# A change to a kernel

A Trainium2 kernel in raw Bass. Each change is traced through the code before it is run; then its result is given, and at the end why.

## The inputs

From the reference program:

~~~python
D_MODEL = 1024
BATCH = 1
SEQ = 512
DEPTH = 1
PLE_DIM = 256
M_HEADS = 4
M_HEAD_DIM = 128
M_WIDTH = M_HEADS * M_HEAD_DIM
M_CHUNK = 64
A_HEADS = 8
A_KV_GROUPS = 2
A_HEAD_DIM = 64
A_WIDTH = A_HEADS * A_HEAD_DIM
KV_WIDTH = A_KV_GROUPS * A_HEAD_DIM
CMP_BLOCK = 32
CMP_STRIDE = 16
CMP_HIDDEN = 128
SEL_BLOCK = 64
N_SELECT = 16
WINDOW = 512
A_Q_BLOCK = 32
ALIBI_MAX = 8.0
MIX_WIDTH = M_WIDTH + A_WIDTH
IN_WIDTH = 4 * M_WIDTH + 2 * M_HEADS + A_WIDTH + 6 * KV_WIDTH + 3 * A_HEADS
D_FF = 2048
CONV_WIDTH = 3
EPS = 1e-6
NEG = -1e30
BIG = 1e30
DEPTH_2 = 2
GRID_W = 64
N_META = 16
HEAD_DIM = 64
ATTN_HEADS = 8
ATTN_KV_HEADS = 2
ATTN_GROUP = ATTN_HEADS // ATTN_KV_HEADS
ATTN_WIDTH = ATTN_HEADS * HEAD_DIM
ATTN_KV_WIDTH = ATTN_KV_HEADS * HEAD_DIM
NA_HEADS = 8
NA_WIDTH = NA_HEADS * HEAD_DIM
NA_KH_MAX = 8
NA_KW = 16
Q_BLOCK = 128
ROPE_THETA = 10000.0
IN_COLS = ATTN_WIDTH * 2 + ATTN_KV_WIDTH * 2 + NA_WIDTH * 4 + D_MODEL * 2
_drawn_inputs = setup_inputs
def setup_inputs(seed=0):
    out = dict(first_inputs(seed))
    for name, value in second_inputs(seed + 1).items():
        if name != "x":
            out[name + "_2"] = value
    return out
def setup_inputs(seed=0):
    import zlib
    import numpy as np
    out = dict(_drawn_inputs(seed))
    spreads = {}
    factors = {'mlstm_norm_g': 3.014,
     'cmp_pos_k': 8.0,
     'cmp_pos_v': 8.0,
     'conv_b': 6.287,
     'ple_norm_g': 7.346,
     'norm_g_2': 6.982,
     'q_norm_g_2': 8.0,
     'k_norm_g_2': 8.0,
     'na_rpb_2': 8.0}
    for name, (base, spread) in spreads.items():
        noise = np.random.default_rng([zlib.crc32(name.encode()), seed]).standard_normal(out[name].shape)
        drawn = base * np.exp(spread * noise) if base else spread * noise
        out[name] = __import__('jax').numpy.asarray(drawn.astype(out[name].dtype))
    for name, factor in factors.items():
        out[name] = (out[name] * factor).astype(out[name].dtype)
    return out
~~~

## The kernel

This version passes the check below. Parts that the changes do not touch are left out, as marked.

~~~python
import math
from contextlib import ExitStack
import concourse.bass as bass
import numpy as np
from concourse import mybir
F32, F32R, BF16 = mybir.dt.float32, mybir.dt.float32r, mybir.dt.bfloat16
ALU, ACT, AX = mybir.AluOpType, mybir.ActivationFunctionType, mybir.AxisListType
P = 128
S, D = 512, 1024
KT, TT = D // P, S // P
EPS, NEG = 1e-6, -1e30
PLE, FF = 256, 2048
MH, MD = 4, 128
AH, AG, AD = 8, 2, 64
# ... lines 15 to 25 left out
META = 16
# ... lines 27 to 82 left out
    at, out = 0, {}
# ... lines 84 to 87 left out
class Tally:
    def step(self, *operands, **options):
        return self
    matmul = transpose = activation = dma_start = then_inc = wait_ge = memset = step
    tensor_tensor = tensor_scalar = scalar_tensor_tensor = tensor_copy = reciprocal = step
    reduce_max = reduce_sum = tensor_tensor_scan = tensor_tensor_reduce = step
class Queue:
# ... lines 95 to 99 left out
    def wait_ge(self, sem, value):
        if self.passed.get(sem.name, 0) < value:
            self.e.wait_ge(sem, value)
            self.passed[sem.name] = value
    def close(self, stage):
        self.ends[stage] = self.latest
class Signal:
    def __init__(self, sem, queue, step=1, stream=False):
        self.sem, self.queue, self.step, self.stream = sem, queue, step, stream
# ... lines 109 to 111 left out
    def __call__(self, *event):
# ... lines 113 to 118 left out
        return self.sem, self.step
    def at(self, *event):
        return self.sem, self.value[event] if self.counted else self.value.get(event, self.step)
# ... lines 122 to 126 left out
    def at(self, *event):
        for s in self.signals:
            if s.has(*event):
                return s.at(*event)
        assert not self.signals[0].counted, event
        return self.signals[0].at(*event)
# ... lines 133 to 144 left out
def program(nc, A):
    ctx = ExitStack()
    with ctx:
        def semaphore(name):
            return ctx.enter_context(nc.semaphore(name))
        PE, AC, DV, PO, SP = queues = [Queue(e, n) for e, n in (
            (nc.tensor, "pe"), (nc.scalar, "act"), (nc.vector, "dve"), (nc.gpsimd, "pool"), (nc.sync, "sp"))]
        compute = (PE, AC, DV, PO)
        signals, rings = [], []
        def signal(queue, name, **how):
            signals.append(Signal(semaphore(name), queue, **how))
            return signals[-1]
# ... lines 157 to 161 left out
        def fence(queue, stage, of=compute):
            for other in of:
                if other.ends.get(stage):
                    queue.wait_ge(*other.ends[stage])
# ... lines 166 to 184 left out
        UNIT = 2048
        RING, AHEAD = 3, 2
        raw_at = [region(4 * UNIT) for _ in range(RING)]
        raw = [place(f"w_raw{i}", [P, UNIT], F32, raw_at[i])[0] for i in range(RING)]
        wlo = [place(f"w_lo{i}", [P, UNIT], F32R, raw_at[i])[0] for i in range(RING)]
        whi = [fixed(f"w_hi{i}", [P, UNIT], F32R) for i in range(RING)]
# ... lines 191 to 196 left out
        own_pair, own_head = small_consts[:, 6:6 + AH], small_consts[:, 6 + AH:6 + 2 * AH]
# ... lines 198 to 378 left out
        for p_ in range(2):
# ... lines 380 to 384 left out
        for l in range(2):
# ... lines 386 to 393 left out
            first_unit["mixed", l] = len(units)
# ... lines 395 to 398 left out
                plan(A["w_o_na_2"][l, :, :], 0, 4, [(c, c + 256)])
# ... lines 400 to 406 stand in the diff
        evac = Either(evac_a, evac_d, x_added, h_low_d)
        next_unit, unit_end, bank_of = {}, {}, {}
        emptied_with = {("cmp2", n): ("cmp", n) for n in range(2)}
        def unit_landed(u):
            pieces = units[u][0]
            return w_landed[u % RING].at(u, len(pieces) - 1 if pieces[0][0] is not None else 1)
        def unit_view(t, u):
            _, kts, n, _ = units[u]
            return t[u % RING][:, 0:kts * n].rearrange("p (k n) -> p k n", k=kts)
        def pe_unit():
            u = next_unit[PE]
            next_unit[PE] += 1
            if not units[u][3]:
                PE.wait_ge(*unit_landed(u))
                return unit_view(raw, u), None, u
            PE.wait_ge(*w_high.at(u))
            PE.wait_ge(*w_low.at(u))
            return unit_view(whi, u), unit_view(wlo, u), u
        def ac_split():
            u = next_unit[AC]
            next_unit[AC] += 1
            if u < len(units) and units[u][3]:
# ... lines 429 to 442 stand in the diff
                u = next_unit[SP]
                next_unit[SP] += 1
                if u >= RING:
                    SP.wait_ge(*product.at(*unit_end.get(u - RING, ())))
                pieces, kts, n, _ = units[u]
                i = u % RING
                dst = unit_view(raw, u)
                for j, (at, width, src) in enumerate(pieces):
# ... lines 451 to 507 left out
        def ac_copy(dst, src, key, scale=None):
# ... lines 509 to 511 left out
        def dv_copy(dst, src, key, scale=None):
# ... lines 513 to 517 left out
        def ac_features_steps(keys, dsts, n, scale=None):
            for j, key in enumerate(keys):
                if j == len(keys) - 1:
                    ac_split()
                if j % 2 == 0:
                    ac_copy(dest(dsts[j], n), feature_view(bank_of[key], n), key, scale(j) if callable(scale) else scale)
# ... lines 524 to 536 stand in the diff
            for t, (t0, tn) in enumerate(tiles):
                b = pe_bank(dense, *name, t)
                pe_tokens(act, t0, tn, w, 0, cn, bank[0:tn, b, 0:cn]).then_inc(*product(*name, t))
                if t == len(tiles) - 1:
                    unit_end[w[2]] = (*name, t)
                yield
        def ac_tokens_steps(name, tiles, dst_of, func=None, cn=256):
            for t, (t0, tn) in enumerate(tiles):
                if t == len(tiles) - 1:
# ... lines 546 to 551 left out
                elif t % 2 == 0:
                    ac_copy(dst, src, (*name, t))
# ... lines 554 to 567 stand in the diff
                for n, stage_ in enumerate(stages):
                    if 0 <= step - n < len(items):
                        stage_(items[step - n])
        def drain(steps):
            for _ in steps:
                pass
        def all_of(*parts):
            for p_ in parts:
                yield from p_
        def first_steps(steps, n):
            for _ in range(n):
                yield next(steps)
        def filled(items, fill, total, *stages_, apart=False):
# ... lines 581 to 593 left out
            drain(fill)
# ... lines 595 to 602 left out
        ones_set, small_in = signal(PO, "ones_set"), landing("small_in")
# ... lines 604 to 614 left out
        def ac_residual_steps(name, n, squares_free=None, acc_free=None):
            for k in range(KT):
                if k % 2:
                    ac_split()
                if squares_free:
# ... lines 620 to 628 left out
                    else:
                        if k > 2:
# ... lines 631 to 641 stand in the diff
                DV.wait_ge(*squared.at(name, 0))
            else:
                DV.wait_ge(*square_sum.at(name, k - 1))
            DV.e.tensor_tensor(acc[:, 0:n], acc[:, 0:n], sq[k % 2][:, 0:n], ALU.add).then_inc(*square_sum(name, k))
# ... lines 646 to 651 stand in the diff
# ... lines 652 to 658 left out
        def pe_sums(name, n):
            PE.wait_ge(*square_sum.at(name, KT - 1))
            PE.wait_ge(*ones_set.at())
            for t, (t0, tn) in enumerate(tok_tiles(n)):
# ... lines 663 to 689 left out
        def dv_norm(name, gain, n, before=None):
# ... lines 691 to 706 left out
        def ac_norm(name, n, before=None):
# ... lines 708 to 725 left out
        def sp_x_in():
# ... lines 727 to 731 left out
            SP.e.dma_start(prm[:, :], A["params"][:, :]).then_inc(*small_in("params"))
            for name, dst in (("rot", rot[:, :]), ("spread", spread[:, :]), ("qscale", qscale), ("hsel", hsel),
                              ("own_pair", own_pair), ("own_head", own_head)):
                sp_table(name, dst, small_in)
            sp_fetch(3)
        def po_x_in():
# ... lines 738 to 745 stand in the diff
# ... lines 746 to 750 left out
            AC.wait_ge(*small_in.at("own_head"))
            ac_split()
        def pe_x_in():
# ... lines 754 to 764 left out
            PE.wait_ge(*small_in.at("own_head"))
            PE.wait_ge(*x_copied.at(2 * TT - 1))
            pe_row("ln1", S)
        def dv_x_in():
# ... lines 769 to 773 left out
            DV.wait_ge(*small_in.at("own_head"))
            DV.wait_ge(*x_squared.at(TT - 1))
# ... lines 776 to 781 stand in the diff
# ... lines 782 to 787 left out
        cmp_zero, block_made = signal(PO, "cmp_zero"), signal(DV, "block_made")
        hid_a, hid_d, cmp_made = signal(AC, "hid_a"), signal(DV, "hid_d"), signal(PE, "cmp_made")
        v_turned = signal(PE, "v_turned")
        H1 = h_of("ln1")
        tiles1 = [(t * P, P) for t in range(TT)]
        def sp_project1():
# ... lines 794 to 802 left out
            for n, w2 in enumerate(("cmp_k_w2", "cmp_v_w2")):
                for p_ in range(2):
                    SP.e.dma_start(cw2[:, n, p_ * AD:p_ * AD + AD], A[w2][:, :]).then_inc(*cw2_in(n, p_))
# ... lines 806 to 828 left out
        def pe_project1():
            pe_gates()
            for a in range(2):
                drain(pe_features_steps(dense_1, [("mq", 2 * a + j) for j in range(2)], S, H1))
            pe_rows()
            for a in range(2):
                drain(pe_features_steps(dense_1, [("mk", 2 * a + j) for j in range(2)], S, H1))
            for a in range(2):
                drain(pe_tokens_steps(dense_1, ("mv", a), tiles1, H1))
# ... lines 838 to 840 left out
        def ac_project1():
# ... lines 842 to 847 left out
            AC.e.activation(gr["f"], bank[32:32 + MH, b, 0:S], ACT.Identity,
                            bias=param("gate_b", 1, 1, slice(0, MH))).then_inc(*gate_in())
# ... lines 850 to 854 left out
            AC.e.activation(gr["a"], gr["a"], ACT.Ln, bias=ones[0:MH, 0:1]).then_inc(*row_exp("ln"))
            for a in range(2):
                drain(ac_features_steps([("mq", 2 * a + j) for j in range(2)], [mqT[:, 2 * a + j, :] for j in range(2)], S,
# ... lines 858 to 860 left out
            for a in range(2):
                drain(ac_features_steps([("mk", 2 * a + j) for j in range(2)], [mkT[:, 2 * a + j, :] for j in range(2)], S))
# ... lines 863 to 868 stand in the diff
# ... lines 869 to 884 left out
            for a in range(2):
                drain(dv_features_steps([("mq", 2 * a + j) for j in range(2)], [mqT[:, 2 * a + j, :] for j in range(2)], S,
                                        scale=MD ** -0.5))
            DV.wait_ge(*rows_turned.at())
            DV.e.tensor_copy(col4[:, 0:2, :, :].rearrange("p a t h -> p (a t h)"),
                             bank[:, bank_of["rows turned",], 0:2 * TT * MH]).then_inc(*evac_d("rows turned"))
            for a in range(2):
                drain(dv_features_steps([("mk", 2 * a + j) for j in range(2)], [mkT[:, 2 * a + j, :] for j in range(2)], S))
            for a in range(2):
# ... lines 894 to 905 stand in the diff
# ... lines 906 to 912 left out
            for h in range(MH + 1):
                for s in range(TT):
                    if h < MH:
# ... lines 916 to 966 left out
        def dv_mlstm_steps():
# ... lines 968 to 998 left out
            DV.wait_ge(*hm_squared.at(MH * TT - 1))
# ... lines 1000 to 1005 left out
            for t in range(TT):
                g = mo[:, t, :].rearrange("p (h d) -> p h d", h=MH)
                DV.e.scalar_tensor_tensor(g, g, 1.0, hm_v[:, t, :, :], ALU.add, ALU.mult).then_inc(*den_step("gated", t))
# ... lines 1009 to 1022 stand in the diff
                PE.wait_ge(*block_made.at(n))
                b = pe_bank(dense_1, "hid", n, 1)
                for p_ in range(2):
                    w1, _, u = pe_unit()
                    for j in range(16):
                        jj = 16 * p_ + j
                        ins = PE.e.matmul(bank[:, b, 0:2 * NC], w1[:, j, :], block[:, jj, :], start=jj == 0, stop=jj == CB - 1)
                    ins.then_inc(*product("hid", n, p_))
                    unit_end[u] = ("hid", n, p_)
                    if p_ == 0:
# ... lines 1033 to 1045 left out
        def ac_compress_steps():
            for n in range(2):
# ... lines 1048 to 1057 left out
                AC.e.activation(h3, h3, ACT.Tanh, scale=math.sqrt(2 / math.pi)).then_inc(*hid_a(n, "tanh"))
                yield
                AC.wait_ge(*cmp_made.at(n))
                if n == 0:
                    for g in range(AG):
                        rows = slice(g * AD, (g + 1) * AD)
                        ins = AC.e.activation(kcT[rows, 0:NC], bank[rows, bank_of[("cmp", "cmp2")[g], n], 0:NC], ACT.Copy)
                else:
# ... lines 1066 to 1068 left out
        def dv_compress_steps():
            for n in range(2):
                for j in range(2):
                    DV.wait_ge(*evac.at("kv", j))
                DV.wait_ge(*cmp_zero.at("block"))
# ... lines 1074 to 1076 left out
                for g in range(AG):
                    rows = slice(g * AD, (g + 1) * AD)
                    ins = DV.e.tensor_tensor(block[rows, :, g * NC:(g + 1) * NC], bass_windows(kvT[rows, n, :]),
# ... lines 1080 to 1086 stand in the diff
                DV.e.tensor_tensor(h3, h3, hx, ALU.mult).then_inc(*hid_d(n, "cube"))
                yield
                DV.wait_ge(*hid_a.at(n, "tanh"))
# ... lines 1090 to 1103 stand in the diff
                          compress, compress):
                next(steps)
                yield
            for q in queries:
                drain(q)
        def mo_at(a):
            return lambda t: (mo[:, t, 256 * a:256 * a + 256], lambda x: x)
        def aq_keys(a):
            return [("aq", 2 * a + j) for j in range(2)]
        kv_keys = [("kv", j) for j in range(2)]
        def pe_rest_steps():
# ... lines 1115 to 1117 left out
            compress = pe_compress_steps()
            yield from rest_order(compress, [pe_features_steps(dense_1, aq_keys(a), S, H1) for a in range(2)])
            for n in range(2):
# ... lines 1121 to 1124 left out
                if n == 0:
                    drain(compress)
# ... lines 1127 to 1136 left out
        def ac_rest_steps():
# ... lines 1138 to 1140 left out
            compress = ac_compress_steps()
# ... lines 1142 to 1144 left out
            for n in range(2):
                ac_copy(kvT[:, 2 + n, :], bank[:, bank_of["ksw", n], 0:S], ("ksw", n))
                yield
                if n == 0:
                    drain(compress)
# ... lines 1150 to 1156 left out
                yield
# ... lines 1158 to 1163 stand in the diff
            yield from rest_order(compress, [dv_features_steps(aq_keys(a), [aqT[:, 2 * a + j, :] for j in range(2)], S,
                                                               scale=lambda j, a=a: qscale[:, 2 * a + j:2 * a + j + 1])
                                             for a in range(2)])
            for n in range(2):
# ... lines 1168 to 1189 stand in the diff
                next(rest, None)
            drain(rest)
        def pe_mlstm():
            mlstm_with(pe_mlstm_steps(), pe_rest_steps())
            PE.close("mlstm")
        def ac_mlstm():
            mlstm_with(ac_mlstm_steps(), ac_rest_steps())
            AC.close("mlstm")
        def dv_mlstm():
            mlstm_with(dv_mlstm_steps(), dv_rest_steps())
            DV.close("mlstm")
        def po_mlstm():
            for k in (KT - 3, KT - 2, KT - 1):
                PO.wait_ge(*h_high.at("ln1", k))
# ... lines 1204 to 1210 stand in the diff
        slots_1 = [item for item in items_1 for _ in range(1 if item[1] else 2)]
        slot_1, number_1 = {}, {item: i for i, item in enumerate(items_1)}
        for i, item in enumerate(slots_1):
# ... lines 1214 to 1286 left out
        def pe_nsa_turn(item):
            t, br, h = item
            s, p_ = slot_1[item], pr_s[number_1[item] % 3]
# ... lines 1290 to 1372 left out
        def pe_mlstm_out_steps():
# ... lines 1374 to 1379 left out
            yield from pe_residual_steps(dense_n, "mix m", h_of("m"), 4, S)
        def ac_mlstm_out_steps():
# ... lines 1382 to 1389 left out
            yield from ac_residual_steps("mix m", S)
        def dv_mlstm_out_steps():
# ... lines 1392 to 1405 stand in the diff
            PE.close("nsa")
        def ac_nsa():
            fence(AC, "mlstm")
            filled(items_1, ac_mlstm_out_steps(), 12, ac_nsa_score, ac_nsa_turn, ac_nsa_value, apart=True)
            AC.close("nsa")
        def dv_nsa():
            fence(DV, "mlstm")
            filled(items_1, dv_mlstm_out_steps(), 12, dv_nsa_score, dv_nsa_turn, dv_nsa_value, apart=True)
# ... lines 1414 to 1420 stand in the diff
            fence(PE, "nsa")
# ... lines 1422 to 1429 left out
            drain(pe_residual_steps(dense_4, "ln2", A_in, 4, S))
            PE.close("mix_out")
        def ac_mix_out():
# ... lines 1433 to 1436 left out
            drain(ac_residual_steps("ln2", S, squares_free="ln1"))
            AC.close("mix_out")
        def dv_mix_out():
            fence(DV, "nsa")
            for k in range(4):
                DV.wait_ge(*product.at("a", k))
                DV.wait_ge(*h_high.at("a", k))
                DV.e.tensor_tensor(H_lo[:, 4 + k, 0:S], bank[:, bank_of["a", k], :], H_hi[:, 4 + k, 0:S].bitcast(F32),
# ... lines 1445 to 1453 stand in the diff
        H2 = h_of("ln2")
        def g_of(p_):
            return G_hi, G_lo, lambda k: (g_high.at(KT * p_ + k), g_low.at(KT * p_ + k))
        def gate_key(c):
            return ("gate", c) if c else ("val", c)
        def sp_ffn():
            sp_fetch(first_unit["ffn"] + RING)
            fence(SP, "mix_out")
            SP.e.dma_start(p_rows[:, :, :], A["p"].rearrange("(t q) d -> q t d", q=P)).then_inc(*p_in("p"))
            SP.e.dma_start(meta[:, :], A["meta"][:, :]).then_inc(*p_in("meta"))
            for n, name in enumerate(("na_first", "na_inner", "na_last")):
                sp_table(name, masks[:, n, :], masks_in)
        def pe_ffn():
# ... lines 1467 to 1469 left out
            for p_ in range(2):
# ... lines 1471 to 1479 left out
                drain(pe_residual_steps(dense_4, "ple" if p_ else "half", g_of(p_), KT, S))
        def ac_ffn():
# ... lines 1482 to 1500 left out
            for p_ in range(2):
                pipeline(list(range(KT * p_, KT * p_ + KT)), gate_in, gate_out)
                if p_ == 0:
                    drain(ac_residual_steps("half", S))
                else:
                    drain(ac_residual_steps("ple", S, squares_free="ln2", acc_free=lambda: sums_made.at("ln2")))
        def dv_ffn():
            fence(DV, "mix_out")
            dv_means("ln2", S)
            dv_diag("ln2", S)
            dv_norm("ln2", "ln2", S)
# ... lines 1512 to 1517 stand in the diff
                                          ALU.mult, ALU.add).then_inc(*g_step(c, 1))
# ... lines 1519 to 1535 left out
            for p_ in range(2):
                pipeline(list(range(KT * p_, KT * p_ + KT)), conv_taps, gated)
                drain(dv_residual_steps("ple" if p_ else "half", S, square=p_ == 1))
        def po_ffn():
            fence(PO, "mix_out")
# ... lines 1541 to 1544 left out
            PO.e.tensor_copy(idb[:, :], ident[:, :])
# ... lines 1546 to 1555 stand in the diff
        def pe_project_p(w, ks_):
# ... lines 1557 to 1630 left out
        def dv_ple():
# ... lines 1632 to 1640 left out
            def sum_both(k):
                if k > 0:
# ... lines 1643 to 1647 left out
                    DV.e.tensor_tensor(acc[:, 0:S], acc[:, 0:S], sq[k % 2][:, 0:S], ALU.add)
# ... lines 1649 to 1654 stand in the diff
                DV.wait_ge(*ple_step.at(k))
# ... lines 1656 to 1662 left out
            DV.close("ple")
# ... lines 1664 to 1674 stand in the diff
        def pe_both_norms():
            PE.wait_ge(*g_sum.at(KT - 1))
            PE.wait_ge(*g_sum.at("meta"))
            for n, src in enumerate((acc, acc_g)):
# ... lines 1679 to 1720 left out
        shifted = [(0, 64)] + [(64 + P * t, P) for t in range(3)] + [(S - 64, 64 + META)]
# ... lines 1722 to 1766 left out
        def dv_z_steps(l, half_):
            y = layers[l]
# ... lines 1769 to 1783 stand in the diff
        def kb_keys(l, a):
            return [("kb", l, 2 * a + j) for j in range(2)]
        def vb_at(l, a):
            return lambda t: (layers[l].vb[0:shifted[t][1], t, 256 * a:256 * a + 256], lambda x: x)
        def pe_qkv_b_steps(l):
            act = h_of("norm_" + layers[l].L)
            for keys in (qb_keys, kb_keys):
                for a in range(2):
                    yield from pe_features_steps(dense_l[l], keys(l, a), T2, act)
            for a in range(2):
                yield from pe_tokens_steps(dense_l[l], ("vb", l, a), shifted, act)
        def ac_qkv_b_steps(l):
            y = layers[l]
            for a in range(2):
                yield from ac_features_steps(qb_keys(l, a), [y.qb[:, 2 * a + j, :] for j in range(2)], T2, scale=AD ** -0.5)
            for a in range(2):
                yield from ac_features_steps(kb_keys(l, a), [y.kb[:, 2 * a + j, :] for j in range(2)], T2)
            for a in range(2):
                yield from ac_tokens_steps(("vb", l, a), shifted, vb_at(l, a))
        def dv_qkv_b_steps(l):
            y = layers[l]
            for a in range(2):
                yield from dv_features_steps(qb_keys(l, a), [y.qb[:, 2 * a + j, :] for j in range(2)], T2, scale=AD ** -0.5)
            for a in range(2):
# ... lines 1808 to 1818 stand in the diff
            PE.wait_ge(*q_squared.at(l, r))
            if r == 0:
                for t, (t0, tn) in enumerate(tiles2):
# ... lines 1822 to 1876 left out
        def po_keys(l):
            y = layers[l]
            PO.wait_ge(*k_mean.at(l))
            PO.e.tensor_tensor(y.ks[:, 1, :, :], y.ks[:, 0, :, :], half[:, 0:2 * TT + 2].rearrange("p (t g) -> p t g", g=2),
                               ALU.pow).then_inc(*k_root(l))
# ... lines 1882 to 1932 left out
        def po_queries(l, j):
            y = layers[l]
            if j % 2:
                cols = slice(2 * j - 2, 2 * j + 2)
                PO.wait_ge(*q_mean.at(l, j))
                PO.e.tensor_tensor(y.rs[:, 1, 0:TT, cols], y.rs[:, 0, 0:TT, cols],
                                   half[:, 0:4 * TT].rearrange("p (t x) -> p t x", t=TT), ALU.pow).then_inc(*q_root(l, j))
# ... lines 1940 to 1971 left out
        def ac_qkv(l, fill):
# ... lines 1973 to 2004 left out
            AC.close(("qkv", l))
        def dv_qkv(l, fill):
            y = layers[l]
            fence(DV, ("mixed", 0) if l else "ple")
            if l == 0:
                dv_both_norms()
            else:
# ... lines 2012 to 2021 stand in the diff
            next(fill)
            b = bank_of["vown", l]
            DV.wait_ge(*product.at("vown", l))
            for g in range(2):
                ins = DV.e.tensor_tensor(y.v_own[:, g * 4 * AD:(g + 1) * 4 * AD].rearrange("p (h d) -> p h d", h=4),
                                         bank[:, b, g * AD:(g + 1) * AD].unsqueeze(1).broadcast_to([P, 4, AD]),
# ... lines 2028 to 2034 stand in the diff
            PO.e.memset(y.rs[:, :, :, :], 1.0)
            PO.e.memset(y.k_own[:, :, :], 0.0)
            PO.e.memset(y.q_own[:, :], 0.0)
            PO.e.memset(y.sq_own[:, :], 0.0).then_inc(*own_zero(l))
            if l == 0:
                po_both_norms()
# ... lines 2041 to 2056 stand in the diff
        tile_step = signal(DV, "tile_step")
# ... lines 2058 to 2083 left out
        def dv_meta_probs(l, ph, t, qn, scale=None):
# ... lines 2085 to 2235 left out
        def dv_gqa(l, fill):
# ... lines 2237 to 2270 left out
            z = dv_z_steps(l, 1)
# ... lines 2272 to 2289 stand in the diff
            PE.wait_ge(*g_flip.at(l, n - 2))
# ... lines 2291 to 2379 left out
        def dv_gated_features(l, ph, after):
            y, n = layers[l], layers[l].n_out
            hi, lo = o_parts(l, ph)
            for k in range(4):
# ... lines 2384 to 2396 left out
                if k % 2 == 0:
                    DV.wait_ge(*(evac_d.at("of", l, ph, k) if y.last else of_meta.at(l, ph, k)))
                    DV.wait_ge(*o_high.at(l, o_event(ph), k))
# ... lines 2400 to 2406 stand in the diff
                if k % 2:
# ... lines 2408 to 2414 stand in the diff
        om_turned = signal(PE, "om_turned")
# ... lines 2416 to 2419 left out
        def pe_na(l, fill):
            y = layers[l]
            fence(PE, ("gqa", l))
# ... lines 2423 to 2472 left out
            mix = pe_mixed_steps(l)
# ... lines 2474 to 2489 left out
        def ac_na(l, fill):
# ... lines 2491 to 2527 left out
            mix = ac_mixed_steps(l)
# ... lines 2529 to 2537 left out
        def dv_na(l, fill):
# ... lines 2539 to 2541 left out
            DV.e.tensor_tensor(y.v_own[:, :].rearrange("p (h d) -> p h d", h=NH), bank[:, 6, :].rearrange("p (h d) -> p h d", h=NH),
                               own_head.unsqueeze(2).broadcast_to([P, NH, AD]), ALU.mult).then_inc(*evac_d("vown2", l))
# ... lines 2544 to 2581 left out
            mix = dv_mixed_steps(l)
            filled(items_a, all_of(fill, first_steps(mix, 4)), 6, score, turn, value)
# ... lines 2584 to 2590 left out
            DV.wait_ge(*near_read(l))
# ... lines 2592 to 2605 stand in the diff
        def dense_of(l, n):
            return dense_l[l] if n < 6 else dense_m[l]
        def pe_mixed_steps(l):
            y, n = layers[l], 0
            act_h = h_of("norm_" + y.L)
            for q in range(4):
                for which, (hi, lo) in enumerate(((y.oa_hi, y.oa_lo), (y.ob_hi, y.ob_lo))):
# ... lines 2613 to 2648 left out
        def dv_mixed_steps(l):
            y = layers[l]
            n = y.n_out
# ... lines 2652 to 2659 stand in the diff
                        DV.wait_ge(*product.at(*key))
                        DV.e.scalar_tensor_tensor(gs, gs, 1.0, feature_view(bank_of[key], n), ALU.add, ALU.mult).then_inc(*evac_d(*key))
                        if which:
# ... lines 2663 to 2665 left out
                            DV.wait_ge(*m_high.at(l, k))
# ... lines 2667 to 2677 stand in the diff
# ... lines 2678 to 2680 left out
            drain(mix)
            drain(pe_residual_steps(dense_m[l], mixed_after(l), mixed_of(l), KT, y.n_out))
            PE.close(("mixed", l))
        def ac_mixed(l, mix):
            y = layers[l]
            fence(AC, ("na", l))
            drain(mix)
            drain(ac_residual_steps(mixed_after(l), y.n_out, squares_free="norm_" + y.L,
                                    acc_free=lambda: norm_row.at("first") if l == 0 else sums_made.at("norm_b")))
            AC.close(("mixed", l))
        def dv_mixed(l, mix):
            fence(DV, ("na", l))
# ... lines 2693 to 2703 stand in the diff
        gained, out_written = signal(AC, "gained"), landing("out_written")
        outputs = [(t, f) for t in range(TT) for f in range(2)]
        def pe_out():
            fence(PE, ("mixed", 1))
# ... lines 2708 to 2745 left out
        def pe_program():
# ... lines 2747 to 2753 left out
            for l in range(2):
# ... lines 2755 to 2757 left out
                mix = pe_na(l, z)
                pe_mixed(l, mix)
            pe_out()
        def ac_program():
# ... lines 2762 to 2768 left out
            for l in range(2):
# ... lines 2770 to 2772 left out
                mix = ac_na(l, z)
                ac_mixed(l, mix)
            ac_out()
        def dv_program():
# ... lines 2777 to 2783 left out
            for l in range(2):
                fill = all_of(dv_z_steps(l, 0), dv_qkv_b_steps(l))
                dv_qkv(l, fill)
                z = dv_gqa(l, fill)
                mix = dv_na(l, z)
                dv_mixed(l, mix)
            dv_out()
        def po_program():
            po_x_in()
            po_root("ln1")
# ... lines 2794 to 2808 stand in the diff
# ... lines 2809 to 2815 left out
        def walk():
            next_unit.update({q: 0 for q in queues})
# ... lines 2818 to 2880 left out
~~~

## The check

Each version is built for the chip and then run in the instruction-level simulator with its race detector on. The run must end, and the outputs must be finite and agree with the reference within bounds. A version can fail by a data race, a semaphore race, a deadlock, NaN or inf, wrong values, a read of memory that it has not written, or a refusal by the build. The simulator fills memory that was never written with NaN and refuses most reads of bytes that still belong to an earlier tile.

## Change 1, to the kernel above

~~~diff
--- before.py
+++ after.py
@@ -400,7 +400,7 @@
             plan_cols(A["w_out_2"][l, :, :], 0, D)
         w_landed = [landing(f"w_landed{i}") for i in range(RING)]
         w_high = signal(AC, "w_high", stream=True)
-        w_low = signal(PO, "w_low", stream=True)
+        w_low = signal(DV, "w_low", stream=True)
         product = signal(PE, "product")
         evac_a, evac_d = signal(AC, "evacuated_a"), signal(DV, "evacuated_d")
         x_added, h_low_d = signal(DV, "x_added"), signal(DV, "h_low_d")
@@ -429,14 +429,14 @@
                 n = units[u][1] * units[u][2]
                 AC.wait_ge(*unit_landed(u))
                 AC.e.activation(whi[u % RING][:, 0:n], raw[u % RING][:, 0:n], ACT.Copy).then_inc(*w_high(u))
-        def po_split():
-            u = next_unit[PO]
-            next_unit[PO] += 1
+        def dv_split():
+            u = next_unit[DV]
+            next_unit[DV] += 1
             if u < len(units) and units[u][3]:
                 n = units[u][1] * units[u][2]
-                PO.wait_ge(*unit_landed(u))
-                PO.wait_ge(*w_high.at(u))
-                PO.e.tensor_tensor(wlo[u % RING][:, 0:n], raw[u % RING][:, 0:n], whi[u % RING][:, 0:n].bitcast(F32),
+                DV.wait_ge(*unit_landed(u))
+                DV.wait_ge(*w_high.at(u))
+                DV.e.tensor_tensor(wlo[u % RING][:, 0:n], raw[u % RING][:, 0:n], whi[u % RING][:, 0:n].bitcast(F32),
                                    ALU.subtract).then_inc(*w_low(u))
         def sp_fetch(upto):
             while next_unit[SP] < min(upto, len(units)):
@@ -524,13 +524,10 @@
                 yield
         def dv_features_steps(keys, dsts, n, scale=None):
             for j, key in enumerate(keys):
+                if j == len(keys) - 1:
+                    dv_split()
                 if j % 2:
                     dv_copy(dest(dsts[j], n), feature_view(bank_of[key], n), key, scale(j) if callable(scale) else scale)
-                yield
-        def po_features_steps(keys):
-            for j, key in enumerate(keys):
-                if j == len(keys) - 1:
-                    po_split()
                 yield
         def pe_tokens_steps(dense, name, tiles, act, cn=256):
             w = pe_unit()
@@ -554,14 +551,11 @@
                 yield
         def dv_tokens_steps(name, tiles, dst_of, cn=256):
             for t, (t0, tn) in enumerate(tiles):
+                if t == len(tiles) - 1:
+                    dv_split()
                 if t % 2:
                     dst, shape = dst_of(t)
                     dv_copy(dst, shape(bank[0:tn, bank_of[(*name, t)], 0:cn]), (*name, t))
-                yield
-        def po_tokens_steps(tiles):
-            for t in range(len(tiles)):
-                if t == len(tiles) - 1:
-                    po_split()
                 yield
         def pipeline(items, *stages):
             for step in range(len(items) + len(stages) - 1):
@@ -631,11 +625,6 @@
                             AC.wait_ge(*square_sum.at(name, k - 2))
                         AC.e.activation(sq[k % 2][:, 0:n], X[:, k, 0:n], ACT.Square).then_inc(*squared(name, k))
                 yield
-        def po_residual_steps():
-            for k in range(KT):
-                if k % 2:
-                    po_split()
-                yield
         def dv_sum_squares(name, k, n):
             DV.wait_ge(*squared.at(name, k))
             if k == 1:
@@ -646,6 +635,8 @@
         def dv_residual_steps(name, n, square=True):
             for k in range(KT):
                 b = bank_of[name, k]
+                if k % 2:
+                    dv_split()
                 DV.wait_ge(*product.at(name, k))
                 DV.e.tensor_tensor(dest(X[:, k, 0:n], n), feature_view(b, n), dest(X[:, k, 0:n], n),
                                    ALU.add).then_inc(*x_added(name, k))
@@ -738,8 +729,6 @@
             PO.e.memset(ones[:, :], 1.0)
             PO.e.memset(half[:, :], -0.5)
             PO.e.memset(var[:, 0:2, :], 1.0).then_inc(*ones_set())
-            PO.wait_ge(*small_in.at("own_head"))
-            po_split()
         def ac_x_in():
             for t in range(TT):
                 AC.wait_ge(*x_in[t][0].at())
@@ -776,6 +765,7 @@
             DV.wait_ge(*ones_set.at())
             DV.e.tensor_scalar(var[:, 0, 0:TT], var[:, 2, 0:TT], 1.0 / D, EPS, ALU.mult, ALU.add).then_inc(*mean_made("ln1"))
             dv_diag("ln1", S)
+            dv_split()
             dv_norm("ln1", "ln1", S)
         dense_1 = ring(0, 1, 2, 3)
         gate_in, gates_turned = signal(AC, "gate_in"), signal(PE, "gates_turned")
@@ -863,6 +853,8 @@
             for a in range(2):
                 drain(ac_tokens_steps(("mv", a), tiles1, mv_at(a)))
         def dv_project1():
+            dv_split()
+            dv_split()
             b = bank_of["gates turned",]
             DV.wait_ge(*gates_turned.at())
             DV.e.tensor_scalar(ag[:, :, :], bank[:, b, 0:P].rearrange("p (t g) -> p t g", t=TT)[:, :, 8:],
@@ -894,12 +886,6 @@
                 drain(dv_tokens_steps(("mv", a), tiles1, mv_at(a)))
         def po_project1():
             po_norm("ln1", S)
-            po_split()
-            po_split()
-            for a in range(4):
-                drain(po_features_steps([0, 1]))
-            for a in range(2):
-                drain(po_tokens_steps(tiles1))
             PO.e.memset(mv[:, :, :, MD:MD + 1], 1.0).then_inc(*mv_ones())
         def pe_mlstm_steps():
             for h in range(MH):
@@ -1009,14 +995,10 @@
                 DV.wait_ge(*den_step.at("gated", t))
                 DV.e.tensor_tensor(g, g, msq[:, 0, t, :].unsqueeze(2).broadcast_to([P, MH, MD]), ALU.mult).then_inc(*mo_made(t))
                 yield
-        def po_mlstm_steps():
-            for step in range(TT * (MH + 1)):
-                yield
+        def po_mlstm_root():
             PO.wait_ge(*den_step.at("mean"))
             PO.e.tensor_tensor(msq[:, 0, :, :].rearrange("p t h -> p (t h)"), msq[:, 1, :, :].rearrange("p t h -> p (t h)"),
                                half[:, 0:TT * MH], ALU.pow).then_inc(*mroot_made())
-            for t in range(TT):
-                yield
         def pe_compress_steps():
             for n in range(2):
                 yield
@@ -1080,7 +1062,9 @@
                                              pe[rows].unsqueeze(2).broadcast_to([AD, CB, NC]), ALU.add)
                 ins.then_inc(*block_made(n))
                 yield
-                yield
+                dv_split()
+                yield
+                dv_split()
                 DV.wait_ge(*hid_a.at(n, "square"))
                 DV.e.tensor_scalar(h3, h3, 0.044715, 1.0, ALU.mult, ALU.add).then_inc(*hid_d(n, "square"))
                 DV.wait_ge(*hid_d.at(n, "square"))
@@ -1090,14 +1074,6 @@
                 DV.e.scalar_tensor_tensor(h3, h3, 1.0, hx, ALU.add, ALU.mult).then_inc(*hid_d(n, "gated"))
                 DV.wait_ge(*hid_d.at(n, "gated"))
                 DV.e.tensor_scalar(hx, h3, 0.5, None, ALU.mult).then_inc(*hid_d(n, "gelu"))
-            yield
-        def po_compress_steps():
-            for n in range(2):
-                yield
-                po_split()
-                yield
-                po_split()
-                yield
             yield
         def rest_order(compress, queries):
             for steps in (compress, queries[0], queries[0], compress, compress, queries[1], compress, queries[1],
@@ -1158,6 +1134,8 @@
         def dv_rest_steps():
             for a in range(2):
                 for t in range(TT):
+                    if t == TT - 1:
+                        dv_split()
                     yield
             yield from dv_features_steps(kv_keys, [kvT[:, j, :] for j in range(2)], S)
             compress = dv_compress_steps()
@@ -1168,22 +1146,10 @@
                 yield
                 if n == 0:
                     drain(compress)
+                dv_split()
                 yield
                 DV.wait_ge(*v_turned.at(n))
                 DV.e.tensor_copy(vs[:, n, :, :].rearrange("p t c -> p (t c)"), bank[:, bank_of["vs", n], :]).then_inc(*evac_d("vs", n))
-                yield
-        def po_rest_steps():
-            for a in range(2):
-                yield from po_tokens_steps(tiles1)
-            yield from po_features_steps(kv_keys)
-            compress = po_compress_steps()
-            yield from rest_order(compress, [po_features_steps(aq_keys(a)) for a in range(2)])
-            for n in range(2):
-                yield
-                if n == 0:
-                    drain(compress)
-                po_split()
-                yield
                 yield
         def mlstm_with(steps, rest):
             for _ in steps:
@@ -1204,7 +1170,7 @@
                 PO.wait_ge(*h_low.at("ln1", k))
             PO.e.memset(block[:, :, :], 0.0).then_inc(*cmp_zero("block"))
             PO.e.memset(kcT[:, :], 0.0).then_inc(*cmp_zero("k"))
-            mlstm_with(po_mlstm_steps(), po_rest_steps())
+            po_mlstm_root()
             PO.close("mlstm")
         pair_order = [0, 4, 1, 5, 2, 6, 3, 7]
         items_1 = [(t, br, h) for t in range(TT) for br in range(3) for h in ([0] if br == 0 else pair_order)]
@@ -1392,14 +1358,12 @@
             for k in range(4):
                 yield
             yield from dv_residual_steps("mix m", S, square=False)
-        def po_mlstm_out_steps():
+        def po_mlstm_out():
             for k in range(4):
                 PO.wait_ge(*evac_a.at("m feat", k))
                 PO.wait_ge(*h_high.at("m", k))
                 PO.e.tensor_tensor(H_lo[:, k, 0:S], m_rows[k % 2][:, :], H_hi[:, k, 0:S].bitcast(F32),
                                    ALU.subtract).then_inc(*h_low_p("m", k))
-                yield
-            yield from po_residual_steps()
         def pe_nsa():
             fence(PE, "mlstm")
             filled(items_1, pe_mlstm_out_steps(), 12, pe_nsa_score, pe_nsa_turn, pe_nsa_value, apart=True)
@@ -1414,7 +1378,7 @@
             DV.close("nsa")
         def po_nsa():
             fence(PO, "mlstm")
-            drain(po_mlstm_out_steps())
+            po_mlstm_out()
             PO.close("nsa")
         A_in = H_hi[:, 4:8, :], H_lo[:, 4:8, :], lambda k: (h_high.at("a", k), h_low.at("a", k))
         def pe_mix_out():
@@ -1445,9 +1409,6 @@
                                    ALU.subtract).then_inc(*h_low_d("a", k))
             drain(dv_residual_steps("ln2", S))
             DV.close("mix_out")
-        def po_mix_out():
-            drain(po_residual_steps())
-            PO.close("mix_out")
         p_in, masks_in, conv_zero = landing("p_in"), landing("masks_in"), signal(PO, "conv_zero")
         g_conv, g_step, g_tanh = signal(AC, "g_conv"), signal(DV, "g_step"), signal(AC, "g_tanh")
         g_high, g_low = signal(AC, "g_high"), signal(DV, "g_low")
@@ -1512,6 +1473,7 @@
             DV.wait_ge(*conv_zero.at())
             def conv_taps(c):
                 n = c % NB
+                dv_split()
                 DV.wait_ge(*g_conv.at(c))
                 DV.wait_ge(*evac_a.at("gate", c))
                 DV.e.scalar_tensor_tensor(acc_[n][:, :], conv[n][:, 1:S + 1], param("conv_w", 16 + c), acc_[n][:, :],
@@ -1546,10 +1508,6 @@
             for n in range(NB):
                 ins = PO.e.memset(conv[n][:, 0:2], 0.0)
             ins.then_inc(*conv_zero())
-            for p_ in range(2):
-                for c in range(KT):
-                    po_split()
-                drain(po_residual_steps())
         ple_step, ple_sq, g_sum = signal(DV, "ple_step"), signal(AC, "ple_sq"), signal(DV, "g_sum")
         H3 = h_of("ple")
         P_in = G_hi, G_lo, lambda k: (h_high.at("p", k), h_low.at("p", k))
@@ -1649,6 +1607,11 @@
                     DV.e.tensor_tensor(acc_g[:, 0:S], acc_g[:, 0:S], gain_sq[k % 2][:, :], ALU.add).then_inc(*g_sum(k))
             for k in range(KT):
                 j = k % 2
+                if j == 0:
+                    if k // 2 < 2:
+                        dv_split()
+                    if k // 2 > 0:
+                        dv_split()
                 DV.wait_ge(*evac_a.at("pg", k // 2, j))
                 DV.wait_ge(*evac_a.at("pp", k))
                 DV.e.scalar_tensor_tensor(gate[:, j, :], gate[:, j, :], 1.0, pp[:, k, :], ALU.add, ALU.mult).then_inc(*ple_step(k))
@@ -1664,11 +1627,6 @@
         def po_ple():
             po_root("ple")
             po_norm("ple", S)
-            for q in range(4):
-                if q < 2:
-                    po_split()
-                if q > 0:
-                    po_split()
             PO.close("ple")
         first_step, first_made = signal(DV, "first_step"), signal(DV, "first_made")
         Y2 = [layers[0].z[:, 2, 0:S], layers[0].z[:, 3, 0:S]]
@@ -1769,15 +1727,12 @@
             n = y.n_out
             for k in range(4):
                 key = ("z", l, half_, k)
+                if k % 2:
+                    dv_split()
                 zs = dest(y.z[:, k, 0:n], n)
                 DV.wait_ge(*z_tanh.at(l, half_, k))
                 DV.wait_ge(*product.at(*key))
                 DV.e.scalar_tensor_tensor(zs, zs, 1.0, feature_view(bank_of[key], n), ALU.add, ALU.mult).then_inc(*evac_d(*key))
-                yield
-        def po_z_steps():
-            for k in range(4):
-                if k % 2:
-                    po_split()
                 yield
         def qb_keys(l, a):
             return [("qb", l, 2 * a + j) for j in range(2)]
@@ -1808,11 +1763,6 @@
                 yield from dv_features_steps(kb_keys(l, a), [y.kb[:, 2 * a + j, :] for j in range(2)], T2)
             for a in range(2):
                 yield from dv_tokens_steps(("vb", l, a), shifted, vb_at(l, a))
-        def po_qkv_b_steps():
-            for a in range(4):
-                yield from po_features_steps([0, 1])
-            for a in range(2):
-                yield from po_tokens_steps(shifted)
         def pe_rope(l, r):
             n = r % 2
             b4 = pe_bank(turned_q[l], "rope", l, r)
@@ -2012,10 +1962,13 @@
                 dv_means("norm_b", T2)
                 dv_diag("norm_b", T2)
                 dv_norm("norm_b", "norm_b", T2)
+            dv_split()
             dv_keys(l)
+            dv_split()
             dv_queries(l, 0)
             dv_scaled_keys(l)
             dv_queries(l, 1)
+            dv_split()
             dv_queries(l, 2)
             next(fill)
             dv_queries(l, 3)
@@ -2028,7 +1981,7 @@
                                          own_pair[:, 4 * g:4 * g + 4].unsqueeze(2).broadcast_to([P, 4, AD]), ALU.mult)
             ins.then_inc(*evac_d("vown", l))
             DV.close(("qkv", l))
-        def po_qkv(l, fill):
+        def po_qkv(l):
             y = layers[l]
             fence(PO, ("mixed", 0) if l else "ple")
             PO.e.memset(y.ks[:, :, :, :], 1.0)
@@ -2041,16 +1994,9 @@
             else:
                 po_root("norm_b")
                 po_norm("norm_b", T2)
-            for n in range(6):
-                if n % 2:
-                    po_split()
-                if n == 1:
-                    po_keys(l)
-                elif n > 2:
-                    po_queries(l, n - 3)
-            next(fill)
-            po_queries(l, 3)
-            next(fill)
+            po_keys(l)
+            for j in range(4):
+                po_queries(l, j)
             PO.close(("qkv", l))
         m_scored, m_max, m_step = signal(PE, "m_scored"), signal(DV, "m_max"), signal(DV, "m_step")
         m_exp, m_sum, m_turned, m_flip = signal(AC, "m_exp"), signal(DV, "m_sum"), signal(PE, "m_turned"), signal(AC, "m_flip")
@@ -2272,18 +2218,15 @@
             dv_gated_features(l, "g", lambda k: next(z) if k % 2 else None)
             DV.close(("gqa", l))
             return z
-        def po_gqa(l, fill):
+        def po_gqa(l):
             y = layers[l]
             fence(PO, ("qkv", l))
-            drain(fill)
             if not y.last:
                 st = y.stat[:, 0, :, :]
                 PO.wait_ge(*mq_step.at(l, "mean"))
                 PO.e.tensor_tensor(st[:, 0, 3:4], st[:, 0, 2:3], half[:, 0:1], ALU.pow).then_inc(*mq_root(l))
-            z = po_z_steps()
-            po_gated_features(l, "g", lambda k: next(z) if k % 2 else None)
+            po_gated_features(l, "g")
             PO.close(("gqa", l))
-            return z
         def pe_meta_queries(l):
             y, n = layers[l], AH * TT
             PE.wait_ge(*g_exp.at(l, n - 2))
@@ -2400,7 +2343,7 @@
                     DV.e.tensor_tensor(lo[:, k, 0:n], y.z[:, k, 0:n], hi[:, k, 0:n].bitcast(F32),
                                        ALU.subtract).then_inc(*o_low_d(l, o_event(ph), k))
                 after(k)
-        def po_gated_features(l, ph, after):
+        def po_gated_features(l, ph):
             y, n = layers[l], layers[l].n_out
             hi, lo = o_parts(l, ph)
             for k in range(4):
@@ -2408,7 +2351,6 @@
                     PO.wait_ge(*o_high.at(l, o_event(ph), k))
                     PO.e.tensor_tensor(lo[:, k, 0:n], y.z[:, k, 0:n], hi[:, k, 0:n].bitcast(F32),
                                        ALU.subtract).then_inc(*o_low_p(l, o_event(ph), k))
-                after(k)
         a_scored, a_taken, a_min, a_exp = signal(PE, "a_scored"), signal(DV, "a_taken"), signal(DV, "a_min"), signal(AC, "a_exp")
         a_turned, a_flip_a, a_flip_d = signal(PE, "a_turned"), signal(AC, "a_flip_a"), signal(DV, "a_flip_d")
         a_flip, a_valued = Either(a_flip_a, a_flip_d), signal(PE, "a_valued")
@@ -2592,14 +2534,11 @@
             dv_gated_features(l, "n", lambda k: next(mix) if k < 2 else None)
             DV.close(("na", l))
             return mix
-        def po_na(l, fill):
+        def po_na(l):
             fence(PO, ("gqa", l))
-            mix = po_mixed_steps()
-            drain(all_of(fill, first_steps(mix, 4)))
             PO.wait_ge(*near_read(l))
-            po_gated_features(l, "n", lambda k: next(mix) if k < 2 else None)
+            po_gated_features(l, "n")
             PO.close(("na", l))
-            return mix
         mixed_sum, m_high, m_low = signal(DV, "mixed_sum"), signal(AC, "m_high"), signal(DV, "m_low")
         def mixed_after(l):
             return "out" if layers[l].last else "norm_b"
@@ -2652,8 +2591,12 @@
             for q in range(4):
                 for which in range(2):
                     for j in range(2):
+                        if j:
+                            dv_split()
                         yield
                     for j in range(2):
+                        if j:
+                            dv_split()
                         k, sl, key = 2 * q + j, 2 * which + j, ("mo", l, q, which, j)
                         gs = dest(y.sg[:, sl, 0:n], n)
                         DV.wait_ge(*evac_a.at("mg", l, q, which, j))
@@ -2667,11 +2610,6 @@
                             DV.e.scalar_tensor_tensor(y.M_lo[:, k, 0:n], s0, 0.5, y.M_hi[:, k, 0:n].bitcast(F32), ALU.mult,
                                                       ALU.subtract).then_inc(*m_low(l, k))
                         yield
-        def po_mixed_steps():
-            for n in range(32):
-                if n % 2:
-                    po_split()
-                yield
         def mixed_of(l):
             return layers[l].M_hi, layers[l].M_lo, lambda k: (m_high.at(l, k), m_low.at(l, k))
         def pe_mixed(l, mix):
@@ -2693,11 +2631,6 @@
             drain(mix)
             drain(dv_residual_steps(mixed_after(l), layers[l].n_out))
             DV.close(("mixed", l))
-        def po_mixed(l, mix):
-            fence(PO, ("na", l))
-            drain(mix)
-            drain(po_residual_steps())
-            PO.close(("mixed", l))
         def sp_mixed(l):
             sp_fetch(first_unit["qkv", l + 1] + RING if l == 0 else len(units))
         turn_o = ring(0, 1, 2, 3, 4, 5, 6)
@@ -2794,15 +2727,12 @@
             po_project1()
             po_mlstm()
             po_nsa()
-            po_mix_out()
             po_ffn()
             po_ple()
             for l in range(2):
-                fill = all_of(po_z_steps(), po_qkv_b_steps())
-                po_qkv(l, fill)
-                z = po_gqa(l, fill)
-                mix = po_na(l, z)
-                po_mixed(l, mix)
+                po_qkv(l)
+                po_gqa(l)
+                po_na(l)
             po_out()
         def sp_program():
             sp_x_in()
~~~

### Trace

1. Hunks, in diff order.
- `w_low` moves from PO to DV.
- `po_split` becomes `dv_split`: reads `raw[u%3]` and `whi[u%3]`, writes `wlo[u%3]`, increments `w_low`.
- `dv_features_steps` and `dv_tokens_steps` split at their last item. The Pool twins go.
- `po_residual_steps` goes. `dv_residual_steps` splits at odd k.
- x_in has one split on DV, before `dv_norm`; project1 has two at its head.
- `po_mlstm_steps` shrinks to `po_mlstm_root`.
- Compress, rest, nsa, mix_out, ffn, ple, z, qkv, gqa, na and mixed have Pool splits removed and DV splits added. `PO.close("mix_out")` and `PO.close(("mixed", l))` go.

2. Legality of the new operand set. DV `tensor_tensor` takes two SBUF inputs, F32 `raw` and `whi.bitcast(F32)`, and writes an F32R output at n ≤ 2048. DV already does this kind of subtract into `H_lo[:, 4 + k, 0:S]`. Both inputs are [P, UNIT] tiles starting at partition 0, so they share a quadrant and the Trainium skill's two-input hang clause does not apply. `wlo` lies exactly on `raw` (`raw_at[i]`). An fp32 `tensor_tensor` has only the 1x mode, so the exact in-place overlap is one ascending stream.

3. Ring order, by slot. Unit 3 lands in slot 0 only after SP waits `product.at(*unit_end.get(0))`. That product follows PE's wait on `w_low.at(0)`, hence DV's read of `raw[0]` and `whi[0]`. AC rewrites `whi[0]` only after unit 3 has landed. DV overwrites `raw` only after `w_high.at(u)`, so AC has read it. The chain is the one Pool had. The landing count for unit u cannot be met by unit u+3, whose load is issued after DV has finished unit u.

4. Does DV make the right number of splits? x_in 1, project1 2: units 0, 1, 2, the three that `sp_fetch(3)` loads without a wait. Then one per pair in mq, mk, and one per mv a: 4 + 2, equal to Pool's `range(4)` plus `range(2)`. Rest: two mo, one kv, compress 2 per n, aq one per a, one per n after, as before. Residuals: k = 1, 3, 5, 7. ffn: 8 per half through `conv_taps`. ple: k = 0 one, k = 2 two, k = 4 one, k = 6 one, total 5; Pool's q loop also gives 1+2+1+1. qkv: 3. Mixed: per `which`, splits at positions 1 and 3 of 4, equal to `n % 2` over 32.

5. Could a DV split deadlock in the plain stages? With gates as unit 0, the split at mq pair 0's last key is unit 3. It needs the product of unit 0, not the pair being evacuated. A middle trip, at unit u, splits u+2 and needs the end of u-1, whose copies DV has already issued. AC splits at the same place, `if j == len(keys) - 1: ac_split()`. No later DV work is needed on these lines.

6. x_in: `dv_split` before `dv_norm("ln1")` needs `w_high` of unit 0, which AC makes at the end of its x_in, after `small_in.at("own_head")`. DV's copies and `mean_made` are issued before. In project1 the two DV splits precede the gate work. The exact AC places are left out; the visible `gate_in` activation reads a PE product, and units 1 and 2 need no product to land.

7. Residual steps: AC at k = 1 calls `ac_split()` first, then squares. Of DV's work in these steps it has at most already waited on `x_added` of k = 0, which DV issued in the previous step. DV at k = 1 splits, then adds. At k = 7 the shape is the same, so no cycle closes.

8. Compress is tighter. DV step 3 is `dv_split()`, then `hid_a.at(n, "square")`, then cube; AC's Tanh needs the cube. If AC split after Tanh, both would stop. AC's split lines are left out; the removed Pool twin splits directly after the yield, and the printed AC line after Tanh is `yield`. `product("hid", n, 0)`, needed for the second split's landing, depends on `block_made(n)`, issued by DV in step 1. Nothing printed gives a cycle.

9. ffn: DV step c runs `conv_taps(c)` and then `gated(c-1)`; AC runs `gate_in(c)` and then `gate_out(c-1)`. A split inside `gate_in(c)` needs AC past `gate_out(c-2)`, which needs DV `gated(c-2)`, issued in DV step c-1. That is ordered. A split in `gate_out` could be trouble; the AC body is left out.

10. qkv: removed Pool order is n=1 split and keys, n=3 split and queries 0, n=4 queries 1, n=5 split and queries 2. DV places its splits before keys, queries 0 and queries 2, the same positions. `dv_scaled_keys` follows the second split. AC would have to use scaled keys before its n=3 split for a cycle; those lines are left out.

11. Mixed: AC's `m_high(l, k)` follows DV's sum of the same step. At position 3 DV has finished position 2, which AC may have waited for. In nsa, gqa and na PE, AC and DV interleave through `filled` with the same totals, so fill j stands at matching slots. The body of `filled` is left out.

12. SP fences: `sp_fetch(first_unit["ffn"] + RING)` precedes `fence(SP, "mix_out")`. DV in mix_out splits at most to first_unit+1, inside that fetch, so SP's wait on DV's close is satisfiable.

13. Pool now runs ahead. Which waits went with its splits? `mv` ones are set right after `po_norm("ln1")`, no longer after many `w_high`. AC and DV write columns 0 to 127 of each head and Pool column 128: disjoint. The x rows are finished before any norm, since the mean needs `x_squared` and PE waits `x_copied`. Whether `mv` overlays anything still live then is not printed. `block` and `kcT` keep explicit waits on `h_high` and `h_low` for k = 5, 6, 7.

14. Later Pool work has its own waits: `den_step.at("mean")`, `h_high.at("m", k)`, `mq_step`, `near_read(l)`, `o_high`, `k_mean`, `q_mean`. The memsets in `po_qkv(1)` stand behind `fence(PO, ("mixed", 0))` over PE, AC and DV. With no close, `if other.ends.get(stage)` skips Pool; its last work in those stages was only splits, and earlier work is closed under "nsa", fenced by the others on entry, and `("na", l)`, fenced by AC and DV on entry.

15. Weighing. Memory order and counts hold. The riskiest new dependence is DV waiting on `w_high` in the same step as AC in compress and ffn, a possible deadlock; the removed Pool steps, aligned with AC's visible ones, speak against it. The riskiest access is the `wlo` write over `raw`, closed by `DV.wait_ge(*w_high.at(u))`. Second is the early `mv` memset. The forecast is a pass.

Verdict before the run: it passes the check (chance of passing: 79 in 100).

### Result

The version failed with a data race.

~~~text
RaceCondition: Single-core race (core 0)
WRITE(kc_69) without proper synchronization with prior op WRITE(kc_69) which is Pool instruction #16, but this WRITE is only synchronized with Pool instructions through #15.
Prior Instruction I-15751 :  PL Memset out=[dt.float32@kc_69_set:[[32, 128], [1, 32]]] mode=Const constant=0  update:S[cmp_zero]++1
Current Instruction I-10871 : ACT Activation wait:S[cmp_made]>=1 out=[dt.float32@kc_69_set:[[32, 64], [1, 31]]] in=[dt.float32@bank_set+512:[[4096, 64], [1, 31]], 0, 1, 0] func=ActivationFunctionType.Copy 
~~~

## Trying a fix

Pool instruction #16 is the memset of kcT, reported as `kc_69`; the ACT Activation copies from `bank` into rows of the same tile for n == 0. It waits only for `cmp_made` >= 1, and its knowledge of Pool ends at #15. That fits the `block` memset just before #16: DV waits for `cmp_zero.at("block")`, makes `block_made`, and PE follows it. Nothing printed waits for `cmp_zero("k")`. Formerly `po_mlstm` queued both memsets before `mlstm_with(po_mlstm_steps(), po_rest_steps())`, so a `w_low` that PE awaited from a later `po_split` covered #16. Moving `w_low` to DV removed that cover. The repair must order the copy after the second increment of `cmp_zero`. A wait on AC beside the writer does so directly.

~~~diff
--- before.py
+++ after.py
@@ -1042,4 +1042,5 @@
                 AC.wait_ge(*cmp_made.at(n))
                 if n == 0:
+                    AC.wait_ge(*cmp_zero.at("k"))
                     for g in range(AG):
                         rows = slice(g * AD, (g + 1) * AD)
~~~

AC's wait counts both `cmp_zero` increments, so Pool's #16 has finished before either copy into kcT. Pool reaches that memset after waits on ln1 values only and before `po_mlstm_root`, so the new wait closes no cycle. No storage changes. The main risk is a second ordering in left-out lines that also rested on Pool's `w_low`, such as the reuse of `m_rows` or a reader of the `mv` ones column. That keeps the chance moderate. Chance of passing: 72 in 100.

The patched version passed the check.

The run confirms that AC's wait on `cmp_zero.at("k")` removes the race and adds no deadlock in the simulator; the patched version was not run on a chip. The patch cures the fault and keeps all of the change, giving up only AC's freedom to copy before Pool's memset. The forecast's "ln1 values only" and its worry about `m_rows` and the `mv` ones column rested on left-out lines.

## Why change 1 failed

The rule comes from the Trainium skill's big-picture page: engines run independently, and unsynchronised access to the same memory is a real hazard. A write by a second engine therefore needs a chain of waits that starts at an increment which shows the first engine's write complete.

Before the change that chain was indirect. It went through `w_low`, which Pool raised after both memsets and which PE awaited in `pe_unit` for the split units that it used before `cmp_made`. The compress products themselves take only `w1`, so the carrier was likely the `w_low` of another unit, such as those of the kv and aq features; the unit table is left out.

A memset of `kcT` that landed after AC's copy would zero compressed keys, and the message shows no wait in the failing version that forbids that order (not run on a chip).

The trace in hindsight. Step 13 went wrong. It asked "Which waits went with its splits?" and then closed with "`block` and `kcT` keep explicit waits on `h_high` and `h_low`". Those waits stand before the memsets and protect earlier accesses. They say nothing about who writes the tiles afterwards. The printed code held the difference: `dv_compress_steps` waits for `cmp_zero`, and the printed lines of `ac_compress_steps` did not.

Step 3 followed `w_low` only as protection for the ring slots, never as the carrier of Pool's progress. Step 14 repeated the one-sided look: for Pool's remaining work it listed what Pool waits for, and on the other side it considered only the stage fences, not a reader or writer within a stage.

Step 15's "Memory order and counts hold" is therefore false. Its ranking named a possible deadlock as the riskiest dependence, and the `wlo` write over `raw` and then the `mv` memset as the riskiest accesses, and left `kcT` out. The patched version passed, so none of those risks showed in the run. The split counts in step 4 recount correctly.

To carry over. When a signal moves from one engine to another, list every other instruction of the old engine that precedes its increments, and find for each a remaining wait, or chain of waits, that orders it before the next engine's access to the same bytes.
